# A change to a kernel

A Trainium2 kernel in raw Bass. Each change is traced through the code before it is run; then its result is given, and at the end why.

## The inputs

From the reference program:

~~~python
D_MODEL = 1024
BATCH = 1
SEQ = 256
DEPTH = 1
DEC_BATCH = 8
DEC_SEQ = 4
PAST_LEN = 1024
PAGE_SIZE = 128
SSD_HEADS = 16
SSD_HEAD_DIM = 64
SSD_INNER = SSD_HEADS * SSD_HEAD_DIM
SSD_GROUPS = 2
SSD_STATE = 128
SSD_CONV = 4
SSD_CHUNK = 128
CONV_DIM = SSD_INNER + 2 * SSD_GROUPS * SSD_STATE
ATT_HEADS = 8
ATT_HEAD_DIM = 64
ATT_WIDTH = ATT_HEADS * ATT_HEAD_DIM
DILATED_PATTERNS = ((128, 1), (512, 4), (2048, 16))
MAX_WINDOW = 2048
ATT_BLOCK = 128
MIX_WIDTH = SSD_INNER + ATT_WIDTH
IN_WIDTH = SSD_INNER + CONV_DIM + SSD_HEADS + 3 * ATT_WIDTH
N_EXPERTS = 32
TOP_K = 4
D_EXPERT = D_MODEL
SWIGLU_LIMIT = 7.0
SWIGLU_ALPHA = 1.702
MOE_BLOCK = 128
NORM_EPS = 1e-5
kernel_name = 'hymba_ssd_dilated_swa_moe_step'
_drawn_inputs = setup_inputs
def setup_inputs(seed: int = 0) -> dict:
    key = jax.random.key(seed)
    ks = jax.random.split(key, 24)
    f32 = jnp.float32
    buf = min(MAX_WINDOW, PAST_LEN)
    def nrm(k, shape, scale):
        return scale * jax.random.normal(k, shape, f32)
    dt0 = jnp.exp(jax.random.uniform(ks[7], (DEPTH, SSD_HEADS), f32, math.log(1e-3), math.log(1e-1)))
    return {
        'x_prompt': nrm(ks[0], (BATCH, SEQ, D_MODEL), 1.0),
        'x_sample': nrm(ks[1], (DEC_BATCH, DEC_SEQ, D_MODEL), 1.0),
        'state_conv': nrm(ks[2], (DEPTH, DEC_BATCH, SSD_CONV - 1, CONV_DIM), 1.0),
        'state_ssm': nrm(ks[3], (DEPTH, DEC_BATCH, SSD_HEADS, SSD_HEAD_DIM, SSD_STATE), 0.5),
        'cache_win_k': nrm(ks[4], (DEPTH, DEC_BATCH, buf, ATT_HEADS, ATT_HEAD_DIM), 1.0),
        'cache_win_v': nrm(ks[5], (DEPTH, DEC_BATCH, buf, ATT_HEADS, ATT_HEAD_DIM), 1.0),
        'norm_mix': 1.0 + nrm(ks[6], (DEPTH, D_MODEL), 0.02),
        'w_in': nrm(ks[8], (DEPTH, D_MODEL, IN_WIDTH), D_MODEL ** -0.5),
        'conv_w': nrm(ks[9], (DEPTH, SSD_CONV, CONV_DIM), SSD_CONV ** -0.5),
        'conv_b': nrm(ks[10], (DEPTH, CONV_DIM), 0.02),
        'dt_bias': dt0 + jnp.log(-jnp.expm1(-dt0)),
        'a_log': jnp.log(jax.random.uniform(ks[11], (DEPTH, SSD_HEADS), f32, 1.0, 16.0)),
        'd_skip': 1.0 + nrm(ks[12], (DEPTH, SSD_HEADS), 0.1),
        'ssd_norm': 1.0 + nrm(ks[13], (DEPTH, SSD_INNER), 0.02),
        'att_norm': 1.0 + nrm(ks[14], (DEPTH, ATT_WIDTH), 0.02),
        'w_out': nrm(ks[15], (DEPTH, MIX_WIDTH, D_MODEL), MIX_WIDTH ** -0.5),
        'norm_ffn': 1.0 + nrm(ks[16], (DEPTH, D_MODEL), 0.02),
        'router_w': nrm(ks[17], (DEPTH, D_MODEL, N_EXPERTS), D_MODEL ** -0.5),
        'router_b': nrm(ks[18], (DEPTH, N_EXPERTS), 0.01),
        'w1': nrm(ks[19], (DEPTH, N_EXPERTS, D_MODEL, 2 * D_EXPERT), D_MODEL ** -0.5),
        'b1': nrm(ks[20], (DEPTH, N_EXPERTS, 2 * D_EXPERT), 0.01),
        'w2': nrm(ks[21], (DEPTH, N_EXPERTS, D_EXPERT, D_MODEL), D_EXPERT ** -0.5),
        'b2': nrm(ks[22], (DEPTH, N_EXPERTS, D_MODEL), 0.01),
        'norm_final': 1.0 + nrm(ks[23], (D_MODEL,), 0.02),
    }
def setup_inputs(seed=0):
    import zlib
    import numpy as np
    out = dict(_drawn_inputs(seed))
    spreads = {}
    factors = {'b1': 8.0, 'b2': 8.0, 'norm_final': 2.903}
    for name, (base, spread) in spreads.items():
        noise = np.random.default_rng([zlib.crc32(name.encode()), seed]).standard_normal(out[name].shape)
        drawn = base * np.exp(spread * noise) if base else spread * noise
        out[name] = __import__('jax').numpy.asarray(drawn.astype(out[name].dtype))
    for name, factor in factors.items():
        out[name] = (out[name] * factor).astype(out[name].dtype)
    return out
~~~

## The kernel

This version passes the check below. Parts that the changes do not touch are left out, as marked.

~~~python
from contextlib import ExitStack
import numpy as np
import concourse.bass as bass
from concourse import mybir
F32 = mybir.dt.float32
BF16 = mybir.dt.bfloat16
I32 = mybir.dt.int32
U32 = mybir.dt.uint32
ALU = mybir.AluOpType
ACT = mybir.ActivationFunctionType
AX_X = mybir.AxisListType.X
P = 128
D = 1024
KT = D // P
SEQ = 256
DB, DT = 8, 4
NS = DB * DT
TOK = SEQ + NS
ROWS = [P, P, NS]
PAST = 1024
H, HP, N = 16, 64, 128
SSD = H * HP
G = 2
CONV = 4
CD = SSD + 2 * G * N
CT = CD // P
AH, AE = 8, 64
AW = AH * AE
MIX = SSD + AW
IN_W = SSD + CD + H + 3 * AW
NE, TOPK = 32, 4
PAIRS = NE // 2
F2 = 2 * D
LIMIT, ALPHA, EPS = 7.0, 1.702, 1e-5
PATTERNS = ((128, 1), (512, 4), (2048, 16))
NEG = -1e30
C = 64
MAX_PASS = -(-TOK // C)
SLOT = 2048
RING = 12
MIX_RING = 5
# ... lines 42 to 45 left out
TILES = ([("q", i, Q0 + i * P) for i in range(4)] + [("k", i, K0 + i * P) for i in range(4)]
         + [("v", i, V0 + i * P) for i in range(4)] + [("x", i, X0 + i * P) for i in range(CT)]
         + [("z", i, Z0 + i * P) for i in range(8)])
NT = len(TILES)
NAT = [n for n, (kind, i, _) in enumerate(TILES) if kind in "kvz" or (kind == "x" and i < 10)]
XP = 3 + SEQ + DB * (3 + DT)
XS0 = 3 + SEQ
XC = XP - 3
def shape_constants():
    parts, at, pos = [], {}, 0
    def put(name, a):
        nonlocal pos
        a = np.asarray(a, np.float32)
        full = np.zeros((P, a.shape[1]), np.float32)
        full[:a.shape[0]] = a
        parts.append(full)
        at[name] = (pos, a.shape[1])
        pos += a.shape[1]
# ... lines 64 to 69 left out
    put("slot", np.tile(r % C, (P, 1)))
# ... lines 71 to 75 left out
    put("expert", np.tile(np.arange(NE), (P, 1)))
    put("expert_row", (r[:, None] % NE) == np.arange(NE + 2)[None, :])
    put("thresholds", np.tile(C * np.arange(1, MAX_PASS), (P, 1)))
    put("seq_of", (s[:, None] // DT) == np.arange(DB)[None, :])
    put("half", (r[:, None] // HP) == np.arange(2)[None, :])
    put("seq_cols", np.tile(((s[None, :] // DT) == np.arange(DB)[:, None]).reshape(1, -1), (P, 1)))
# ... lines 82 to 87 left out
    def bias(h, d):
        count = sum(((d >= 0) & (d % dil == 0) & (d // dil <= w // dil)).astype(np.float64)
                    for w, dil in PATTERNS)
        return np.where(count > 0, -slopes[h] * d + np.log(np.maximum(count, 1)), NEG)
# ... lines 92 to 104 left out
CONSTS, CONST_AT, BIAS_OLD, BIAS_PROMPT = shape_constants()
def mixer_steps():
    steps, nat = [], 0
    def proj(n):
        steps.append(("proj", n))
    def back(last):
        nonlocal nat
        if nat < len(NAT) and NAT[nat] <= last:
            steps.append(("nat", nat))
            nat += 1
# ... lines 115 to 152 left out
STEPS = mixer_steps()
NAT_ON_DVE = [i for i in range(len(NAT)) if i < 8 and i % 2 == 0]
NAT_ON_ACT = [i for i in range(len(NAT)) if i not in NAT_ON_DVE]
def ring_items():
    items = []
    for kind, i in STEPS:
        if kind == "proj" and i % 2 == 1:
            items.append(("w_in", i - 1))
        if kind == "ktrans":
            items += [("k", i, 0), ("k", i, 1)]
        if kind == "pv":
            items += [("v", i, 0), ("v", i, 1)]
    return items + [("w_out", i) for i in range(MIX // P // 2)]
ITEMS = ring_items()
ITEM_AT = {item: n for n, item in enumerate(ITEMS)}
def hymba_step(nc, a, o):
    ctx = ExitStack()
    with ctx:
        sems = {}
        def sem(name):
            if name not in sems:
                sems[name] = ctx.enter_context(nc.semaphore(name))
            return sems[name]
        ring = ctx.enter_context(nc.sbuf_tensor("ring", [P, RING * SLOT], F32))
        WORDS = 28500
        own = ctx.enter_context(nc.sbuf_tensor("own", [P, WORDS], F32))
        ps = ctx.enter_context(nc.psum_tensor("ps", [P, 8, 512], F32))
        used = [0]
        def take(words):
            used[0] += words
            assert used[0] <= WORDS, used[0]
            return own[:, used[0] - words:used[0]]
        def sub(region, start, words):
            return region[:, start:start + words]
        def d3(ap, b):
            return ap.rearrange("p (a b) -> p a b", b=b)
        def d4(ap, b, c):
            return ap.rearrange("p (a b c) -> p a b c", b=b, c=c)
        consts = take(CONSTS.shape[1])
        def const(name, rows=P):
            start, n = CONST_AT[name]
            return consts[0:rows, start:start + n]
        ident = const("ident")
        h = d3(take(3 * D), D)
        r_xn = take(3 * D)
        xn = d3(r_xn, D)
# ... lines 199 to 201 left out
        r_xbcP = take(CT * XP)
# ... lines 203 to 210 left out
        r_z = take(3 * SSD)
# ... lines 212 to 220 left out
        vecs = take(28)
        bvec = take(80)
        stat = take(64)
# ... lines 224 to 229 left out
        def work_take(words):
            wk[0] += words
            assert wk[0] <= (RING - MIX_RING) * SLOT
            return work[:, wk[0] - words:wk[0]]
# ... lines 234 to 265 left out
        GM = sub(r_v, SSD, 2 * P)
        CTm = [sub(r_xnT, G * DB * N, DB * NS), sub(r_v, SSD + 2 * P, DB * NS)]
        ex = [r_small[:, 48 * i:48 * i + 48] for i in range(2)]
        edx = r_small[:, 96:160]
        squares = sub(r_qk, 1024 + SSD, 256).bitcast(BF16)
        xT = sub(r_xbcP, 0, 512)
        S1 = d3(sub(r_xbcP, 512, 3 * 2 * C), 2 * C)
        S2 = d3(sub(r_xbcP, 896, 3 * 2 * C), 2 * C)
        sel = d3(sub(r_xbcP, 1280, C).bitcast(BF16), C)
        GT = sub(r_xbcP, 1344, TOK)
        xg, xl, sg, gg = (sub(r_xbcP, 1632 + i * 512, 512) for i in range(4))
        gT = sub(r_v, 0, 512)
        ysb = sub(r_v, 512, D)
# ... lines 279 to 297 left out
        def le(c):
            return const("le") if c < 2 else const("le_s", NS)
        def gt(c):
            return const("gt") if c < 2 else const("gt_s", NS)
        def same(c):
            return const("ones") if c < 2 else const("same_s", NS)
        def cols(c):
            return slice(P * c, P * c + ROWS[c])
        def stat2(hd, which):
            return st4[:, 8 * which + hd:8 * which + hd + 1]
        block = ctx.enter_context(nc.Block())
        def slot(n):
            return ring[:, n * SLOT:(n + 1) * SLOT]
        def mix_full(eng, item):
            n = ITEM_AT[item]
            eng.wait_ge(sem(f"slot_full{n % MIX_RING}"), 16 * (n // MIX_RING + 1))
        MIX_LOADS = [len([n for n in range(len(ITEMS)) if n % MIX_RING == s]) for s in range(MIX_RING)]
        def moe_slot(j):
            return (MIX_RING + j) % RING
        def moe_base(s):
            return 16 * MIX_LOADS[s] if s < MIX_RING else 0
        def wait_proj_out(eng, n):
            if n % 2 == 0:
                eng.wait_ge(sem("proj_out_act"), n // 2 + 1)
            else:
                eng.wait_ge(sem("proj_out_dve"), n // 2 + 1)
        def wait_nat_out(eng, i):
            if i in NAT_ON_DVE:
                eng.wait_ge(sem("nat_out_dve"), NAT_ON_DVE.index(i) + 1)
            else:
                eng.wait_ge(sem("nat_out_act"), NAT_ON_ACT.index(i) + 1)
        UT = [n for n in NAT if TILES[n][0] in "vz"]
# ... lines 330 to 383 left out
            def expert_loads(e, it):
                for j in range(RING):
                    s = moe_slot(j)
                    sp.wait_ge(sem("expert_slot_used"), it * RING + (j + 1))
                    if j < KT:
                        dst, src = slot(s), w1[bass.ds(e, 1), j].rearrange("e p c -> p (e c)")
                    else:
                        k2 = 2 * (j - KT)
                        dst, src = d3(slot(s), D), w2[bass.ds(e, 1), :, k2:k2 + 2].rearrange("e p k c -> p (e k) c")
                    sp.dma_start(dst, src).then_inc(sem(f"slot_full{s}"), 16)
# ... lines 394 to 439 left out
            def decays_in(batch):
                c, hb = batch // 4, batch % 4
                n = ROWS[c]
                if batch >= 2:
                    pool.wait_ge(sem("seg_ps"), batch - 1)
                nc.gpsimd.tensor_tensor(
                    dAm[batch % 2].rearrange("p (h s) -> p h s", h=4)[0:n, :, 0:n],
                    gt(c).unsqueeze(1).broadcast_to([n, 4, n]),
                    dA[0:n, 16 * c + 4 * hb:16 * c + 4 * hb + 4].unsqueeze(2).broadcast_to([n, 4, n]),
                    ALU.mult).then_inc(sem("dAm_ready"), 1)
            def gated(c):
                n = ROWS[c]
                pool.wait_ge(sem("z_ready"), c + 1)
                pool.wait_ge(sem("yd_out"), c + 1)
                nc.gpsimd.tensor_tensor(y[0:n, c, :], y[0:n, c, :], z[0:n, c, :], ALU.mult).then_inc(sem("yz_ready"), 1)
# ... lines 455 to 511 left out
        def _(act):
            def square_sums(i):
                n = ROWS[i]
                nc.scalar.activation(xn[0:n, i, :], h[0:n, i, :], ACT.Square, scale=D ** -0.5, accum_out=stat[0:n, i:i + 1]).then_inc(sem("ss_ready"), 1)
            def norm_rows(call):
                act.wait_ge(sem("ss_ready"), 3 * call + 3)
                nc.scalar.activation(stat[:, 16:19], stat[:, 0:3], ACT.Sqrt, bias=stat[:, 60:61]).then_inc(sem("rt_ready"), 1)
                if call < 2:
                    act.wait_ge(sem("rstd_ready"), call + 1)
                    nc.scalar.activation(xn[:, 0, :], h[:, 0, :], ACT.Copy, scale=stat[:, 20:21]).then_inc(sem("xn_ready"), 1)
            def xT_evac(call, g0):
                for k in range(1, KT, 2):
                    act.wait_ge(sem("xnT_ps"), call * KT + k + 1)
                    nc.scalar.activation(xnT[:, k, :], ps[:, k % 4, 0:TOK], ACT.Copy, scale=vecs[:, g0 + k:g0 + k + 1]).then_inc(sem("xnT_act"), 1)
# ... lines 526 to 597 left out
            def chunk_sums(c):
                n = ROWS[c]
                act.wait_ge(sem("yz_ready"), c + 1)
                for g in range(G):
                    if 2 * c + g:
                        act.wait_ge(sem("y_sums"), 2 * c + g)
                    nc.scalar.activation(squares[0:n], y[0:n, c, 512 * g:512 * g + 512], ACT.Square, scale=512 ** -0.5,
                                         accum_out=stat[0:n, 2 * c + g:2 * c + g + 1]).then_inc(sem("y_sums"), 1)
# ... lines 606 to 626 left out
            for b in range(0, DB, 2):
                act.wait_ge(sem("stT_ps"), b + 1)
                if b:
                    act.wait_ge(sem("yo_s_ps"), b - 1)
                nc.scalar.activation(stT[0], ps[:, 0:2, :].rearrange("p a b -> p (a b)"), ACT.Copy).then_inc(sem("stT_act"), 1)
                if b == 2:
                    chunk_sums(1)
# ... lines 634 to 644 left out
            act.wait_ge(sem("mix_ss"), 1)
            nc.scalar.activation(dts[:, 0:9], stat[:, 0:9], ACT.Sqrt).then_inc(sem("mix_rt"), 1)
            act.wait_ge(sem("mix_rstd"), 1)
            for g in range(G):
                nc.scalar.activation(y[:, 0, 512 * g:512 * g + 512], y[:, 0, 512 * g:512 * g + 512], ACT.Copy, scale=dts[:, 16 + g:17 + g])
            nc.scalar.activation(att[:, 0, :], att[:, 0, :], ACT.Copy, scale=dts[:, 22:23]).then_inc(sem("mix_ready"), 1)
            for k in range(1, 12, 2):
                act.wait_ge(sem("mixT_ps"), k + 1)
                nc.scalar.activation(mixT[:, k, :], ps[:, k % 4, 0:TOK], ACT.Copy, scale=vecs[:, 16 + k:17 + k]).then_inc(sem("mixT_act"), 1)
            for count, i in enumerate((2, 1)):
                act.wait_ge(sem("h_mixed"), count + 1)
                square_sums(i)
            xT_evac(1, 8)
            act.wait_ge(sem("h_mixed"), 3)
            square_sums(0)
            act.wait_ge(sem("router_ps"), 1)
            nc.scalar.activation(partial, ps[:, 4, 0:TOK], ACT.Copy).then_inc(sem("router_act"), 1)
            norm_rows(1)
            act.wait_ge(sem("router_dve"), 1)
            nc.scalar.activation(e4, e4, ACT.Exp).then_inc(sem("router_act"), 1)
            act.wait_ge(sem("moe_free"), 1)
            act.wait_ge(sem("router_ps"), 4)
            nc.scalar.activation(GT[0:NE], ps[0:NE, 5, 0:TOK], ACT.Copy).then_inc(sem("GT_ready"), 1)
            act.wait_ge(sem("passes_ready"), 1)
            npass = act.value_load(passes_i, min_val=1, max_val=MAX_PASS)
            with act.Fori(0, npass) as p:
                with act.Fori(0, PAIRS) as pair:
                    pt = p * PAIRS + pair
                    for u in range(2):
                        act.wait_ge(sem("glu_ready"), 2 * pt + (u + 1))
                        nc.scalar.activation(sg, xg, ACT.Sigmoid, scale=ALPHA).then_inc(sem("sig_ready"), 1)
                        act.wait_ge(sem("gT_ps"), 2 * pt + (u + 1))
                        nc.scalar.activation(gT, ps[:, 5 * u, :], ACT.Copy).then_inc(sem("gT_ready"), 1)
                        if u == 0:
                            act.wait_ge(sem("GT_ps"), pt + 2)
                            nc.scalar.activation(GT, ps[:, 3, 0:TOK], ACT.Copy).then_inc(sem("GT_ready"), 1)
                        act.wait_ge(sem("expert_slot_used"), 2 * RING * pt + (2 + u) * RING)
                        for half in range(2):
                            nc.scalar.activation(ysb[C * u:C * u + C, 512 * half:512 * half + 512],
                                                 ps[C * half:C * half + C, 4, :], ACT.Copy).then_inc(sem("ysb_ready"), 1)
            total = npass * (4 * PAIRS)
            for i, count in ((2, 6), (1, 7), (0, 8)):
                act.wait_ge(sem("comb_read"), total + count)
                square_sums(i)
            norm_rows(2)
        @block.vector
        def _(dve):
            chain = [0]
            def link(ins):
                chain[0] += 1
                ins.then_inc(sem("dve_link"), 1)
                dve.wait_ge(sem("dve_link"), chain[0])
            def both(bank):
                return ps[:, bank:bank + 2, :].rearrange("p a b -> p (a b)")
            def row_scales(call):
                dve.wait_ge(sem("rt_ready"), call + 1)
                nc.vector.reciprocal(stat[:, 20:23], stat[:, 16:19]).then_inc(sem("rstd_ready"), 1)
                dve.wait_ge(sem("rstd_ready"), call + 1)
            def scale_rows():
                for i in (1, 2):
                    n = ROWS[i]
                    nc.vector.tensor_scalar(xn[0:n, i, :], h[0:n, i, :], stat[0:n, 20 + i:21 + i], None, ALU.mult).then_inc(sem("xn_ready"), 1)
            def xT_evac(call, g0):
                for k in range(0, KT, 2):
                    dve.wait_ge(sem("xnT_ps"), call * KT + k + 1)
                    nc.vector.tensor_scalar(xnT[:, k, :], ps[:, k % 4, 0:TOK], vecs[:, g0 + k:g0 + k + 1], None, ALU.mult).then_inc(sem("xnT_dve"), 1)
            dve.wait_ge(zeroed, 3)
            dve.wait_ge(sem("x_in"), 32)
            nc.vector.tensor_tensor_reduce(xn[:, 1, :], h[:, 1, :], h[:, 1, :], 1.0 / D, 0.0, ALU.mult, ALU.add, stat[:, 1:2]).then_inc(sem("ss_ready"), 1)
            dve.wait_ge(sem("vecs_to_lanes"), 1)
            nc.vector.tensor_copy(vecs, ps[:, 7, 0:28]).then_inc(sem("vecs_ready"), 1)
            nc.vector.tensor_copy(bvec, ps[:, 7, 32:112]).then_inc(sem("vecs_ready"), 1)
            row_scales(0)
# ... lines 718 to 864 left out
            def chunk_start(c):
                n = ROWS[c]
                dve.wait_ge(sem("gram_ps"), c + 1)
                if c:
                    dve.wait_ge(sem("M_ready"), 4 * c)
                if c == 2:
                    dve.wait_ge(sem("Xd_ready"), 1)
                link(nc.vector.tensor_tensor(d3(GM, P)[0:n, :, 0:n], d3(ps[:, 0, 0:2 * P], P)[0:n, :, 0:n],
                                             le(c).unsqueeze(1).broadcast_to([n, G, n]), ALU.mult))
                e = ex[c % 2]
                link(nc.vector.tensor_copy(e[0:n, 16:48], ps[0:n, 1, 0:32]))
                nc.vector.tensor_tensor(e[0:n, 0:16], e[0:n, 32:48], e[0:n, 16:32], ALU.subtract).then_inc(sem("cs_ready"), 1)
            def weights(batch):
                c, hb = batch // 4, batch % 4
                n = ROWS[c]
                dve.wait_ge(sem("L_ready"), batch + 1)
                if batch >= 2:
                    dve.wait_ge(sem("yd_ps"), batch - 1)
                nc.vector.tensor_tensor(d3(Mb[batch % 2], P)[0:n, :, 0:n], d3(Lb[batch % 2], P)[0:n, :, 0:n],
                                        GM[0:n, (hb // 2) * P:(hb // 2) * P + n].unsqueeze(1).broadcast_to([n, 4, n]),
                                        ALU.mult).then_inc(sem("M_ready"), 1)
            def add_carried(c):
                n = ROWS[c]
                dve.wait_ge(sem("DX_ready"), c + 1)
                dve.wait_ge(sem("yo_ps"), c)
                dve.wait_ge(sem("ex_ready"), c + 1)
                for g in range(G):
                    src = ps[0:n, 6 + g, :] if c == 1 else ps[NS * g:NS * g + NS, 6, :]
                    nc.vector.tensor_tensor(d3(tmp1[0:n, 512 * g:512 * g + 512], HP), d3(src, HP),
                                            ex[c % 2][0:n, 16 + 8 * g:24 + 8 * g].unsqueeze(2).broadcast_to([n, 8, HP]), ALU.mult).then_inc(sem("yo_out"), 1)
                dve.wait_ge(sem("yo_out"), 2 * c)
                link(nc.vector.tensor_tensor(y[0:n, c, :], y[0:n, c, :], tmp1[0:n], ALU.add))
            def add_diagonal(c):
                n = ROWS[c]
                dve.wait_ge(sem("DX_ready"), c + 1)
                dve.wait_ge(sem("yd_ps"), 4 * c + 4)
                nc.vector.tensor_tensor(y[0:n, c, :], y[0:n, c, :], both(4)[0:n], ALU.add).then_inc(sem("yd_out"), 1)
# ... lines 902 to 926 left out
            def new_state(j):
                if j % 2 == 0:
                    dve.wait_ge(sem("decayed"), j // 2 + 1)
                else:
                    dve.wait_ge(sem("decayed_act"), j // 2 + 2)
                dve.wait_ge(sem("fs_ps"), j + 1)
                nc.vector.tensor_tensor(state[:, :, j, :], state[:, :, j, :], d3(both(2 * (j % 4)), N), ALU.add).then_inc(sem("state_new"), 1)
# ... lines 934 to 969 left out
            for i in range(3):
                ins = nc.vector.max_index(idx8[:, i, :].bitcast(U32), top8[:, i, :], logit[:, i, :])
            nc.vector.tensor_tensor(e4, top8[:, :, 0:TOPK], top8[:, :, 0:1].broadcast_to([P, 3, TOPK]), ALU.subtract).then_inc(sem("router_dve"), 1)
            dve.wait_ge(sem("router_dve"), 1)
            link(nc.vector.tensor_copy(idxf, idx8.bitcast(U32)))
# ... lines 975 to 993 left out
            nc.vector.tensor_scalar(posm, posm, -1.0, None, ALU.add).then_inc(sem("pos_shifted"), 1)
            nc.vector.tensor_copy(stat[:, 28:29], stat[:, 0:1]).then_inc(sem("hid_read"), 1)
            nc.vector.tensor_copy(stat[:, 29:30], stat[:, 0:1]).then_inc(sem("comb_read"), 4)
            nc.vector.tensor_copy(stat[:, 30:31], stat[:, 0:1]).then_inc(sem("xT_ready"), 1)
            dve.wait_ge(sem("passes_ready"), 1)
            def add_outputs():
                nc.vector.tensor_tensor(h[0:NS, 2, 0:512], h[0:NS, 2, 0:512], ps[0:NS, 5, :], ALU.add).then_inc(sem("comb_read"), 1)
                nc.vector.tensor_tensor(h[0:NS, 2, 512:D], h[0:NS, 2, 512:D], ps[NS:2 * NS, 5, :], ALU.add).then_inc(sem("comb_read"), 1)
                nc.vector.tensor_tensor(h[:, 1, :], h[:, 1, :], both(3), ALU.add).then_inc(sem("comb_read"), 1)
                nc.vector.tensor_tensor(h[:, 0, :], h[:, 0, :], both(6), ALU.add).then_inc(sem("comb_read"), 1)
            def pair_views(e, rows, tiles):
                n = tiles.stop - tiles.start
                shape = [rows, n, 2, C]
                places, weights = (t[0:rows, tiles, bass.ds(e, 2)].unsqueeze(3).broadcast_to(shape) for t in (posm, gate))
                s1, s2 = (t[0:rows, tiles].rearrange("p i (u c) -> p i u c", u=2) for t in (S1, S2))
                slots = const("slot", rows)[:, 0:C].unsqueeze(1).unsqueeze(1).broadcast_to(shape)
                return places, weights, slots, s1, s2
            def build_selections(e, builds):
                for rows, tiles in ((P, slice(0, 2)), (NS, slice(2, 3))):
                    places, _, slots, s1, _ = pair_views(e, rows, tiles)
                    nc.vector.tensor_tensor(s1, slots, places, ALU.is_equal).then_inc(sem("S_ready"), 1)
                dve.wait_ge(sem("S_ready"), 4 * builds + 2)
                for rows, tiles in ((P, slice(0, 2)), (NS, slice(2, 3))):
                    _, weights, _, s1, s2 = pair_views(e, rows, tiles)
                    nc.vector.tensor_tensor(s2, s1, weights, ALU.mult).then_inc(sem("S_ready"), 1)
            def build_b1_rows(e):
                nc.vector.tensor_copy(sel[0:96], const("expert_row", 96)[:, bass.ds(e, 2)].unsqueeze(2).broadcast_to([96, 2, C])).then_inc(sem("sel_ready"), 1)
            def expert_inputs(gathers, u):
                dve.wait_ge(sem("gather_ps"), gathers)
                nc.vector.tensor_tensor(d3(xT, C), d3(ps[:, 5 * u, :], C), vecs[:, 8:16].unsqueeze(2).broadcast_to([P, KT, C]), ALU.mult).then_inc(sem("xT_ready"), 1)
            dve.wait_ge(sem("moe_free"), 1)
            npass = dve.value_load(passes_i, min_val=1, max_val=MAX_PASS)
            with dve.Fori(0, npass) as p:
                dve.wait_ge(sem("pos_shifted"), p + 1)
                dve.wait_ge(sem("gather_ps"), p * (NE + 1) + 1)
                dve.wait_ge(sem("GT_ps"), p * PAIRS + 1)
                dve.wait_ge(sem("hid_read"), p * NE + 1)
                build_selections(0, p * (PAIRS + 1))
                build_b1_rows(0)
                expert_inputs(p * (NE + 1) + 2, 0)
                with dve.Fori(0, PAIRS) as pair:
                    pt = p * PAIRS + pair
                    for u in range(2):
                        et = 2 * pt + u
                        dve.wait_ge(sem("expert_slot_used"), 2 * RING * pt + (RING * u + RING + KT))
                        hid = d3(both(1), 2)
                        nc.vector.tensor_scalar(xg, hid[:, :, 0], LIMIT, None, ALU.min).then_inc(sem("glu_ready"), 1)
                        nc.vector.tensor_scalar(xl, hid[:, :, 1], -LIMIT, LIMIT, ALU.max, ALU.min).then_inc(sem("hid_read"), 1)
                        dve.wait_ge(sem("hid_read"), et + 2)
                        nc.vector.scalar_tensor_tensor(xl, xl, 1.0, xg, ALU.add, ALU.mult).then_inc(sem("lin_glu"), 1)
                        dve.wait_ge(sem("lin_glu"), et + 1)
                        dve.wait_ge(sem("sig_ready"), et + 1)
                        nc.vector.tensor_tensor(gg, xl, sg, ALU.mult).then_inc(sem("g_ready"), 1)
                        if u == 0:
                            dve.wait_ge(sem("comb_ps"), pt + 1)
                            dve.wait_ge(sem("comb_read"), 4 * pt + 4)
                            add_outputs()
                        expert_inputs(p * (NE + 1) + 2 * pair + (3 + u), 1 - u)
                        if u == 0:
                            dve.wait_ge(sem("GT_ps"), pt + 2)
                            build_selections(2 * pair + 2, p * (PAIRS + 1) + pair + 1)
                        else:
                            build_b1_rows(2 * pair + 2)
                nc.vector.tensor_scalar(posm, posm, float(-C), None, ALU.add).then_inc(sem("pos_shifted"), 1)
            dve.wait_ge(sem("comb_ps"), npass * PAIRS + 1)
            dve.wait_ge(sem("comb_read"), npass * (4 * PAIRS) + 4)
            add_outputs()
            dve.wait_ge(sem("comb_read"), npass * (4 * PAIRS) + 8)
            row_scales(2)
            dve.wait_ge(sem("nfin_in"), 16)
            for i in range(3):
                n = ROWS[i]
                nc.vector.scalar_tensor_tensor(h[0:n, i, :], h[0:n, i, :], stat[0:n, 20 + i:21 + i], nfin[0:n], ALU.mult, ALU.mult).then_inc(sem("y_final"), 1)
        @block.tensor
        def _(pe):
            pe.wait_ge(sem("const_in"), 16)
            pe.wait_ge(sem("vec_in"), 16 * 8)
            nc.tensor.transpose(ps[:, 7, 0:28], rows_small[0:28, 0:P], ident[0:28, 0:28])
            nc.tensor.matmul(ps[:, 7, 32:112], const("ones")[0:1, :], rows_small[0:1, P:P + 80], start=True, stop=True).then_inc(sem("vecs_to_lanes"), 1)
            def transposed_tokens(call):
                if call == 0:
# ... lines 1075 to 1225 left out
            def gram(c):
                n = ROWS[c]
                if c:
                    pe.wait_ge(sem("cs_ready"), c)
                for g in range(G):
                    nc.tensor.matmul(ps[0:n, 0, g * P:g * P + n], xbcT[:, 8 + g, cols(c)], xbcT[:, 10 + g, cols(c)], start=True, stop=True)
                nc.tensor.matmul(ps[0:n, 1, 0:H], le(c), dA[0:n, H * c:H * c + H], start=True, stop=True)
                nc.tensor.matmul(ps[0:n, 1, H:2 * H], same(c), dA[0:n, H * c:H * c + H], start=True, stop=True).then_inc(sem("gram_ps"), 1)
            def log_decays(batch):
                n = ROWS[batch // 4]
                pe.wait_ge(sem("dAm_ready"), batch + 1)
                if batch >= 2:
                    pe.wait_ge(sem("L_ready"), batch - 1)
                for u in range(4):
                    last = nc.tensor.matmul(ps[0:n, 2 + batch % 2, u * P:u * P + n], d3(dAm[batch % 2], P)[0:n, u, 0:n], le(batch // 4), start=True, stop=True)
                last.then_inc(sem("seg_ps"), 1)
            def diagonal(batch):
                c = batch // 4
                n = ROWS[c]
                pe.wait_ge(sem("M_ready"), batch + 1)
                pe.wait_ge(sem("X_ready"), c + 1)
                if batch % 4 == 0 and c:
                    pe.wait_ge(sem("yd_out"), c)
                for u in range(4):
                    hd = 4 * (batch % 4) + u
                    last = nc.tensor.matmul(ps[0:n, 4 + hd // 8, (hd % 8) * HP:(hd % 8 + 1) * HP], d3(Mb[batch % 2], P)[0:n, u, 0:n],
                                            xs[0:n, c, hd * HP:(hd + 1) * HP], start=True, stop=True)
                last.then_inc(sem("yd_ps"), 1)
            def chunk_state(c):
                pe.wait_ge(sem("Xd_ready"), c + 1)
                for g in range(G):
                    last = nc.tensor.matmul(ps[:, 6 + g, :], Bn[:, c, g * N:(g + 1) * N], Xd[c][:, 512 * g:512 * g + 512], start=True, stop=True)
                last.then_inc(sem("st_ps"), 1)
# ... lines 1259 to 1284 left out
            def old_state(b):
                if b >= 2:
                    pe.wait_ge(sem("stT_dve" if b % 2 else "stT_act"), b // 2)
                for j in range(8):
                    last = nc.tensor.transpose(ps[:, 2 * (b % 2) + j // 4, (j % 4) * P:(j % 4 + 1) * P], state[:, b, j, :], ident)
                last.then_inc(sem("stT_ps"), 1)
# ... lines 1291 to 1368 left out
            for c in range(3):
                n = ROWS[c]
                last = nc.tensor.matmul(ps[0:1, 3, 3 * NE:4 * NE], const("ones", n)[:, 0:1], mask[0:n, c, :], start=(c == 0), stop=(c == 2))
                if c < 2:
                    last.then_inc(sem(("gather_ps", "GT_ps")[c]), 1)
            last.then_inc(sem("router_ps"), 1)
            pe.wait_ge(sem("router_dve"), 3)
            for c in range(3):
                n = ROWS[c]
                last = nc.tensor.transpose(ps[0:NE, 5, cols(c)], gate[0:n, c, 0:NE], ident[0:n, 0:n])
            last.then_inc(sem("router_ps"), 1)
            def combine():
                for half in range(2):
                    nc.tensor.matmul(ps[NS * half:NS * half + NS, 5, :], GT[:, cols(2)], ysb[:, 512 * half:512 * half + 512], start=True, stop=True)
                for c, bank in ((1, 3), (0, 6)):
                    for half in range(2):
                        last = nc.tensor.matmul(ps[:, bank + half, :], GT[:, cols(c)], ysb[:, 512 * half:512 * half + 512], start=True, stop=True)
                last.then_inc(sem("comb_ps"), 1)
            def gather(u, ks):
                for k in ks:
                    for c in range(3):
                        n = ROWS[c]
                        last = nc.tensor.matmul(ps[:, 5 * u, k * C:(k + 1) * C], xn[0:n, c, k * P:(k + 1) * P], S1[0:n, c, C * u:C * u + C], start=(c == 0), stop=(c == 2))
                if ks[-1] == KT - 1:
                    last.then_inc(sem("gather_ps"), 1)
            pe.wait_ge(sem("b2_in"), 16)
            pe.wait_ge(sem("xn_ready"), 6)
            pe.wait_ge(sem("moe_free"), 1)
            pe.wait_ge(sem("passes_ready"), 1)
            npass = pe.value_load(passes_i, min_val=1, max_val=MAX_PASS)
            with pe.Fori(0, npass) as p:
                pe.wait_ge(sem("S_ready"), p * (4 * PAIRS + 4) + 2)
                pe.wait_ge(sem("xT_ready"), p * (NE + 1) + 1)
                gather(0, range(KT))
                with pe.Fori(0, PAIRS) as pair:
                    pt = p * PAIRS + pair
                    for u in range(2):
                        et = 2 * pt + u
                        if u == 0:
                            pe.wait_ge(sem("sel_ready"), p * (PAIRS + 1) + pair + 1)
                        pe.wait_ge(sem("hid_read"), et + 1)
                        for m in range(2):
                            for half in range(2):
                                last = nc.tensor.matmul(ps[C * half:C * half + C, 1 + m, :], sel[0:96, u], b1p[0:96, D * half + 512 * m:D * half + 512 * m + 512], start=True, stop=False)
                        pe.wait_ge(sem("xT_ready"), p * (NE + 1) + 2 * pair + (2 + u))
                        for k in range(KT):
                            s = moe_slot(k)
                            pe.wait_ge(sem(f"slot_full{s}"), 32 * pt + (16 * u + moe_base(s) + 16))
                            for m in range(2):
                                for half in range(2):
                                    last = nc.tensor.matmul(ps[C * half:C * half + C, 1 + m, :], xT[:, k * C:(k + 1) * C],
                                                            slot(s)[:, D * half + 512 * m:D * half + 512 * m + 512], start=False, stop=(k == KT - 1))
                            last.then_inc(sem("expert_slot_used"), 1)
                        if u == 0:
                            pe.wait_ge(sem("GT_ready"), pt + 1)
                            pe.wait_ge(sem("ysb_ready"), 4 * pt + 1)
                            pe.wait_ge(sem("comb_read"), 4 * pt + 4)
                            combine()
                        else:
                            pe.wait_ge(sem("S_ready"), p * (4 * PAIRS + 4) + 4 * pair + 6)
                            gather(0, range(5))
                        pe.wait_ge(sem("g_ready"), et + 1)
                        for j in range(4):
                            last = nc.tensor.transpose(ps[:, 5 * u, j * P:(j + 1) * P], gg[:, j * P:(j + 1) * P], ident)
                        last.then_inc(sem("gT_ps"), 1)
                        if u == 0:
                            pe.wait_ge(sem("comb_read"), 4 * pt + 6)
                            gather(1, range(KT))
                            pe.wait_ge(sem("comb_read"), 4 * pt + 7)
                            pe.wait_ge(sem("S_ready"), p * (4 * PAIRS + 4) + 4 * pair + 4)
                            for c in range(3):
                                n = ROWS[c]
                                last = nc.tensor.transpose(ps[:, 3, cols(c)], S2[0:n, c, :], ident[0:n, 0:n])
                            last.then_inc(sem("GT_ps"), 1)
                        else:
                            gather(0, range(5, KT))
                            pe.wait_ge(sem("ysb_ready"), 4 * pt + 3)
                        pe.wait_ge(sem("gT_ready"), et + 1)
                        for k in range(KT):
                            s = moe_slot(KT + k // 2)
                            if k % 2 == 0:
                                pe.wait_ge(sem(f"slot_full{s}"), 32 * pt + (16 * u + moe_base(s) + 16))
                            for half in range(2):
                                last = nc.tensor.matmul(ps[C * half:C * half + C, 4, :], gT[:, (k % 4) * P + C * (k // 4):(k % 4) * P + C * (k // 4) + C],
                                                        slot(s)[:, D * (k % 2) + 512 * half:D * (k % 2) + 512 * half + 512], start=(k == 0), stop=(k == KT - 1))
                            if k % 2 == 1:
                                last.then_inc(sem("expert_slot_used"), 1)
            pe.wait_ge(sem("GT_ready"), npass * PAIRS + 1)
            pe.wait_ge(sem("ysb_ready"), npass * (4 * PAIRS) + 1)
            pe.wait_ge(sem("comb_read"), npass * (4 * PAIRS) + 4)
            combine()
INPUTS = ["x_prompt", "x_sample", "state_conv", "state_ssm", "cache_win_k", "cache_win_v", "norm_mix", "w_in", "conv_w", "conv_b",
          "dt_bias", "a_log", "d_skip", "ssd_norm", "att_norm", "w_out", "norm_ffn", "router_w", "router_b", "w1", "b1", "w2", "b2", "norm_final"]
OUTPUTS = [("y_prompt", (SEQ, D), (1, SEQ, D)), ("y_sample", (NS, D), (DB, DT, D)),
           ("conv_prompt", (3, CD), (1, 1, 3, CD)), ("ssm_prompt", (H, HP, N), (1, 1, H, HP, N)),
# ... lines 1464 to 1466 left out
def kernel(**inputs):
    from concourse import bacc
    from concourse.bass_utils import run_bass_kernel_spmd
    nc = bacc.Bacc("TRN2", target_bir_lowering=False, num_devices=1)
    arrays = {name: np.ascontiguousarray(inputs[name]) for name in INPUTS}
    arrays |= {"consts": CONSTS, "bias_old": BIAS_OLD, "bias_prompt": BIAS_PROMPT}
    a = {n: nc.dram_tensor("in_" + n, v.shape, mybir.dt.from_np(v.dtype), kind="ExternalInput").ap() for n, v in arrays.items()}
    o = {n: nc.dram_tensor("out_" + n, shape, F32, kind="ExternalOutput").ap() for n, shape, _ in OUTPUTS}
    hymba_step(nc, a, o)
    r = run_bass_kernel_spmd(nc, [{"in_" + n: v for n, v in arrays.items()}], core_ids=[0])
    return tuple(r.results[0]["out_" + n].reshape(full) for n, _, full in OUTPUTS)
~~~

## The check

Each version is built for the chip and then run in the instruction-level simulator with its race detector on. The run must end, and the outputs must be finite and agree with the reference within bounds. A version can fail by a data race, a semaphore race, a deadlock, NaN or inf, wrong values, a read of memory that it has not written, or a refusal by the build. The simulator fills memory that was never written with NaN and refuses most reads of bytes that still belong to an earlier tile. The race detector takes semaphore waits and drains, with what follows from them, as order. Queue order serves between TensorE's matmuls and transposes, except in the row-tile case below; on another engine it does not order a compute instruction's write after an earlier compute instruction's read, whatever the distance. It also counts as data races, when nothing orders them, two engines on one PSUM bank and 32-partition quadrant, reads included; two matmuls from different row tiles of one tiling mode into one bank and quadrant; and two Pool instructions in which different Q7 cores both read or both write the same 16 partitions, the cores being counted from each operand's start partition. A wait on an engine's compute instruction covers its earlier compute instructions. Most reads of SBUF or PSUM bytes last written under another tensor's name are refused, padding included.

## Change 1, to the kernel above

~~~diff
--- before.py
+++ after.py
@@ -268,7 +268,8 @@
         ex = [r_small[:, 48 * i:48 * i + 48] for i in range(2)]
         edx = r_small[:, 96:160]
         squares = sub(r_qk, 1024 + SSD, 256).bitcast(BF16)
-        xT = sub(r_xbcP, 0, 512)
+        xT = d3(sub(r_z, F2 // 2, D), 2 * C)
+        xg_nat = sub(r_z, F2 // 2 + D, D)
         S1 = d3(sub(r_xbcP, 512, 3 * 2 * C), 2 * C)
         S2 = d3(sub(r_xbcP, 896, 3 * 2 * C), 2 * C)
         sel = d3(sub(r_xbcP, 1280, C).bitcast(BF16), C)
@@ -667,14 +668,20 @@
             nc.scalar.activation(GT[0:NE], ps[0:NE, 5, 0:TOK], ACT.Copy).then_inc(sem("GT_ready"), 1)
             act.wait_ge(sem("passes_ready"), 1)
             npass = act.value_load(passes_i, min_val=1, max_val=MAX_PASS)
+            def evacuate_gather(gathers):
+                act.wait_ge(sem("gather_ps"), gathers)
+                nc.scalar.activation(xg_nat[:, 0:512], ps[:, 6, :], ACT.Copy).then_inc(sem("gather_act"), 1)
             with act.Fori(0, npass) as p:
+                evacuate_gather(p * (2 * PAIRS + 2) + 1)
                 with act.Fori(0, PAIRS) as pair:
                     pt = p * PAIRS + pair
                     for u in range(2):
                         act.wait_ge(sem("glu_ready"), 2 * pt + (u + 1))
                         nc.scalar.activation(sg, xg, ACT.Sigmoid, scale=ALPHA).then_inc(sem("sig_ready"), 1)
+                        if u == 1:
+                            evacuate_gather(p * (2 * PAIRS + 2) + 2 * pair + 3)
                         act.wait_ge(sem("gT_ps"), 2 * pt + (u + 1))
-                        nc.scalar.activation(gT, ps[:, 5 * u, :], ACT.Copy).then_inc(sem("gT_ready"), 1)
+                        nc.scalar.activation(gT, ps[:, 0, :], ACT.Copy).then_inc(sem("gT_ready"), 1)
                         if u == 0:
                             act.wait_ge(sem("GT_ps"), pt + 2)
                             nc.scalar.activation(GT, ps[:, 3, 0:TOK], ACT.Copy).then_inc(sem("GT_ready"), 1)
@@ -683,7 +690,7 @@
                             nc.scalar.activation(ysb[C * u:C * u + C, 512 * half:512 * half + 512],
                                                  ps[C * half:C * half + C, 4, :], ACT.Copy).then_inc(sem("ysb_ready"), 1)
             total = npass * (4 * PAIRS)
-            for i, count in ((2, 6), (1, 7), (0, 8)):
+            for i, count in ((0, 5), (2, 7), (1, 8)):
                 act.wait_ge(sem("comb_read"), total + count)
                 square_sums(i)
             norm_rows(2)
@@ -994,13 +1001,14 @@
             nc.vector.tensor_scalar(posm, posm, -1.0, None, ALU.add).then_inc(sem("pos_shifted"), 1)
             nc.vector.tensor_copy(stat[:, 28:29], stat[:, 0:1]).then_inc(sem("hid_read"), 1)
             nc.vector.tensor_copy(stat[:, 29:30], stat[:, 0:1]).then_inc(sem("comb_read"), 4)
-            nc.vector.tensor_copy(stat[:, 30:31], stat[:, 0:1]).then_inc(sem("xT_ready"), 1)
             dve.wait_ge(sem("passes_ready"), 1)
-            def add_outputs():
+            def add_outputs(combines):
+                dve.wait_ge(sem("comb_ps"), combines + 1)
+                nc.vector.tensor_tensor(h[:, 0, :], h[:, 0, :], both(6), ALU.add).then_inc(sem("comb_read"), 1)
                 nc.vector.tensor_tensor(h[0:NS, 2, 0:512], h[0:NS, 2, 0:512], ps[0:NS, 5, :], ALU.add).then_inc(sem("comb_read"), 1)
                 nc.vector.tensor_tensor(h[0:NS, 2, 512:D], h[0:NS, 2, 512:D], ps[NS:2 * NS, 5, :], ALU.add).then_inc(sem("comb_read"), 1)
-                nc.vector.tensor_tensor(h[:, 1, :], h[:, 1, :], both(3), ALU.add).then_inc(sem("comb_read"), 1)
-                nc.vector.tensor_tensor(h[:, 0, :], h[:, 0, :], both(6), ALU.add).then_inc(sem("comb_read"), 1)
+                dve.wait_ge(sem("comb_ps"), combines + 2)
+                nc.vector.tensor_tensor(h[:, 1, :], h[:, 1, :], both(1), ALU.add).then_inc(sem("comb_read"), 1)
             def pair_views(e, rows, tiles):
                 n = tiles.stop - tiles.start
                 shape = [rows, n, 2, C]
@@ -1018,19 +1026,20 @@
                     nc.vector.tensor_tensor(s2, s1, weights, ALU.mult).then_inc(sem("S_ready"), 1)
             def build_b1_rows(e):
                 nc.vector.tensor_copy(sel[0:96], const("expert_row", 96)[:, bass.ds(e, 2)].unsqueeze(2).broadcast_to([96, 2, C])).then_inc(sem("sel_ready"), 1)
-            def expert_inputs(gathers, u):
-                dve.wait_ge(sem("gather_ps"), gathers)
-                nc.vector.tensor_tensor(d3(xT, C), d3(ps[:, 5 * u, :], C), vecs[:, 8:16].unsqueeze(2).broadcast_to([P, KT, C]), ALU.mult).then_inc(sem("xT_ready"), 1)
+            def expert_inputs(gathers):
+                dve.wait_ge(sem("gather_ps"), 2 * gathers)
+                nc.vector.tensor_copy(xg_nat[:, 512:D], ps[:, 7, :]).then_inc(sem("gather_dve"), 1)
+                for half in range(2):
+                    dve.wait_ge(sem("xT_ps"), 2 * gathers - 1 + half)
+                    nc.vector.tensor_tensor(xT[:, 4 * half:4 * half + 4, :], d3(ps[:, 3 + 2 * half, :], 2 * C),
+                                            vecs[:, 8 + 4 * half:12 + 4 * half].unsqueeze(2).broadcast_to([P, 4, 2 * C]), ALU.mult).then_inc(sem("xT_ready"), 1)
             dve.wait_ge(sem("moe_free"), 1)
             npass = dve.value_load(passes_i, min_val=1, max_val=MAX_PASS)
             with dve.Fori(0, npass) as p:
                 dve.wait_ge(sem("pos_shifted"), p + 1)
-                dve.wait_ge(sem("gather_ps"), p * (NE + 1) + 1)
-                dve.wait_ge(sem("GT_ps"), p * PAIRS + 1)
-                dve.wait_ge(sem("hid_read"), p * NE + 1)
                 build_selections(0, p * (PAIRS + 1))
                 build_b1_rows(0)
-                expert_inputs(p * (NE + 1) + 2, 0)
+                expert_inputs(p * (PAIRS + 1) + 1)
                 with dve.Fori(0, PAIRS) as pair:
                     pt = p * PAIRS + pair
                     for u in range(2):
@@ -1045,19 +1054,16 @@
                         dve.wait_ge(sem("sig_ready"), et + 1)
                         nc.vector.tensor_tensor(gg, xl, sg, ALU.mult).then_inc(sem("g_ready"), 1)
                         if u == 0:
-                            dve.wait_ge(sem("comb_ps"), pt + 1)
                             dve.wait_ge(sem("comb_read"), 4 * pt + 4)
-                            add_outputs()
-                        expert_inputs(p * (NE + 1) + 2 * pair + (3 + u), 1 - u)
-                        if u == 0:
+                            add_outputs(2 * pt)
                             dve.wait_ge(sem("GT_ps"), pt + 2)
                             build_selections(2 * pair + 2, p * (PAIRS + 1) + pair + 1)
                         else:
+                            expert_inputs(p * (PAIRS + 1) + pair + 2)
                             build_b1_rows(2 * pair + 2)
                 nc.vector.tensor_scalar(posm, posm, float(-C), None, ALU.add).then_inc(sem("pos_shifted"), 1)
-            dve.wait_ge(sem("comb_ps"), npass * PAIRS + 1)
             dve.wait_ge(sem("comb_read"), npass * (4 * PAIRS) + 4)
-            add_outputs()
+            add_outputs(npass * (2 * PAIRS))
             dve.wait_ge(sem("comb_read"), npass * (4 * PAIRS) + 8)
             row_scales(2)
             dve.wait_ge(sem("nfin_in"), 16)
@@ -1369,8 +1375,8 @@
             for c in range(3):
                 n = ROWS[c]
                 last = nc.tensor.matmul(ps[0:1, 3, 3 * NE:4 * NE], const("ones", n)[:, 0:1], mask[0:n, c, :], start=(c == 0), stop=(c == 2))
-                if c < 2:
-                    last.then_inc(sem(("gather_ps", "GT_ps")[c]), 1)
+                if c == 1:
+                    last.then_inc(sem("GT_ps"), 1)
             last.then_inc(sem("router_ps"), 1)
             pe.wait_ge(sem("router_dve"), 3)
             for c in range(3):
@@ -1379,18 +1385,26 @@
             last.then_inc(sem("router_ps"), 1)
             def combine():
                 for half in range(2):
-                    nc.tensor.matmul(ps[NS * half:NS * half + NS, 5, :], GT[:, cols(2)], ysb[:, 512 * half:512 * half + 512], start=True, stop=True)
-                for c, bank in ((1, 3), (0, 6)):
-                    for half in range(2):
-                        last = nc.tensor.matmul(ps[:, bank + half, :], GT[:, cols(c)], ysb[:, 512 * half:512 * half + 512], start=True, stop=True)
+                    nc.tensor.matmul(ps[:, 6 + half, :], GT[:, cols(0)], ysb[:, 512 * half:512 * half + 512], start=True, stop=True)
+                for half in range(2):
+                    last = nc.tensor.matmul(ps[NS * half:NS * half + NS, 5, :], GT[:, cols(2)], ysb[:, 512 * half:512 * half + 512], start=True, stop=True)
                 last.then_inc(sem("comb_ps"), 1)
-            def gather(u, ks):
-                for k in ks:
+            def combine_middle():
+                for half in range(2):
+                    last = nc.tensor.matmul(ps[:, 1 + half, :], GT[:, cols(1)], ysb[:, 512 * half:512 * half + 512], start=True, stop=True)
+                last.then_inc(sem("comb_ps"), 1)
+            def gather():
+                for half in range(2):
                     for c in range(3):
                         n = ROWS[c]
-                        last = nc.tensor.matmul(ps[:, 5 * u, k * C:(k + 1) * C], xn[0:n, c, k * P:(k + 1) * P], S1[0:n, c, C * u:C * u + C], start=(c == 0), stop=(c == 2))
-                if ks[-1] == KT - 1:
+                        last = nc.tensor.matmul(ps[:, 6 + half, :], S1[0:n, c, :], xn[0:n, c, 512 * half:512 * half + 512], start=(c == 0), stop=(c == 2))
                     last.then_inc(sem("gather_ps"), 1)
+            def inputs_to_lanes(gathers):
+                for half in range(2):
+                    pe.wait_ge(sem(("gather_act", "gather_dve")[half]), gathers)
+                    for j in range(4):
+                        last = nc.tensor.transpose(ps[:, 3 + 2 * half, j * P:(j + 1) * P], xg_nat[:, (4 * half + j) * P:(4 * half + j + 1) * P], ident)
+                    last.then_inc(sem("xT_ps"), 1)
             pe.wait_ge(sem("b2_in"), 16)
             pe.wait_ge(sem("xn_ready"), 6)
             pe.wait_ge(sem("moe_free"), 1)
@@ -1398,25 +1412,30 @@
             npass = pe.value_load(passes_i, min_val=1, max_val=MAX_PASS)
             with pe.Fori(0, npass) as p:
                 pe.wait_ge(sem("S_ready"), p * (4 * PAIRS + 4) + 2)
-                pe.wait_ge(sem("xT_ready"), p * (NE + 1) + 1)
-                gather(0, range(KT))
+                pe.wait_ge(sem("comb_read"), p * (4 * PAIRS) + 4)
+                gather()
+                pe.wait_ge(sem("GT_ready"), p * PAIRS + 1)
+                inputs_to_lanes(p * (PAIRS + 1) + 1)
                 with pe.Fori(0, PAIRS) as pair:
                     pt = p * PAIRS + pair
                     for u in range(2):
                         et = 2 * pt + u
                         if u == 0:
                             pe.wait_ge(sem("sel_ready"), p * (PAIRS + 1) + pair + 1)
+                        else:
+                            pe.wait_ge(sem("comb_read"), 4 * pt + 8)
                         pe.wait_ge(sem("hid_read"), et + 1)
                         for m in range(2):
                             for half in range(2):
                                 last = nc.tensor.matmul(ps[C * half:C * half + C, 1 + m, :], sel[0:96, u], b1p[0:96, D * half + 512 * m:D * half + 512 * m + 512], start=True, stop=False)
-                        pe.wait_ge(sem("xT_ready"), p * (NE + 1) + 2 * pair + (2 + u))
+                        if u == 0:
+                            pe.wait_ge(sem("xT_ready"), p * (2 * PAIRS + 2) + 2 * pair + 2)
                         for k in range(KT):
                             s = moe_slot(k)
                             pe.wait_ge(sem(f"slot_full{s}"), 32 * pt + (16 * u + moe_base(s) + 16))
                             for m in range(2):
                                 for half in range(2):
-                                    last = nc.tensor.matmul(ps[C * half:C * half + C, 1 + m, :], xT[:, k * C:(k + 1) * C],
+                                    last = nc.tensor.matmul(ps[C * half:C * half + C, 1 + m, :], xT[:, k, C * u:C * u + C],
                                                             slot(s)[:, D * half + 512 * m:D * half + 512 * m + 512], start=False, stop=(k == KT - 1))
                             last.then_inc(sem("expert_slot_used"), 1)
                         if u == 0:
@@ -1424,24 +1443,24 @@
                             pe.wait_ge(sem("ysb_ready"), 4 * pt + 1)
                             pe.wait_ge(sem("comb_read"), 4 * pt + 4)
                             combine()
+                            pe.wait_ge(sem("hid_read"), et + 2)
+                            combine_middle()
                         else:
                             pe.wait_ge(sem("S_ready"), p * (4 * PAIRS + 4) + 4 * pair + 6)
-                            gather(0, range(5))
+                            gather()
                         pe.wait_ge(sem("g_ready"), et + 1)
                         for j in range(4):
-                            last = nc.tensor.transpose(ps[:, 5 * u, j * P:(j + 1) * P], gg[:, j * P:(j + 1) * P], ident)
+                            last = nc.tensor.transpose(ps[:, 0, j * P:(j + 1) * P], gg[:, j * P:(j + 1) * P], ident)
                         last.then_inc(sem("gT_ps"), 1)
                         if u == 0:
-                            pe.wait_ge(sem("comb_read"), 4 * pt + 6)
-                            gather(1, range(KT))
-                            pe.wait_ge(sem("comb_read"), 4 * pt + 7)
                             pe.wait_ge(sem("S_ready"), p * (4 * PAIRS + 4) + 4 * pair + 4)
                             for c in range(3):
                                 n = ROWS[c]
                                 last = nc.tensor.transpose(ps[:, 3, cols(c)], S2[0:n, c, :], ident[0:n, 0:n])
                             last.then_inc(sem("GT_ps"), 1)
                         else:
-                            gather(0, range(5, KT))
+                            pe.wait_ge(sem("GT_ready"), pt + 2)
+                            inputs_to_lanes(p * (PAIRS + 1) + pair + 2)
                             pe.wait_ge(sem("ysb_ready"), 4 * pt + 3)
                         pe.wait_ge(sem("gT_ready"), et + 1)
                         for k in range(KT):
@@ -1456,7 +1475,9 @@
             pe.wait_ge(sem("GT_ready"), npass * PAIRS + 1)
             pe.wait_ge(sem("ysb_ready"), npass * (4 * PAIRS) + 1)
             pe.wait_ge(sem("comb_read"), npass * (4 * PAIRS) + 4)
+            pe.wait_ge(sem("xT_ready"), npass * (2 * PAIRS + 2))
             combine()
+            combine_middle()
 INPUTS = ["x_prompt", "x_sample", "state_conv", "state_ssm", "cache_win_k", "cache_win_v", "norm_mix", "w_in", "conv_w", "conv_b",
           "dt_bias", "a_log", "d_skip", "ssd_norm", "att_norm", "w_out", "norm_ffn", "router_w", "router_b", "w1", "b1", "w2", "b2", "norm_final"]
 OUTPUTS = [("y_prompt", (SEQ, D), (1, SEQ, D)), ("y_sample", (NS, D), (DB, DT, D)),
~~~

### Trace

1. Hunks in order.
 - Views: `xT` moves to `sub(r_z, F2 // 2, D)` as [128, 8, 128]; new `xg_nat` at `sub(r_z, F2 // 2 + D, D)`.
 - Act: `evacuate_gather` (bank 6 to `xg_nat[:, 0:512]`, `gather_act`); the gT copy always reads bank 0; final `square_sums` order becomes 0, 2, 1.
 - DVE: initial `xT_ready` increment removed; `add_outputs` takes `comb_ps` counts and reads banks 6-7, 5, 1-2; `expert_inputs` runs once per pair; three prologue waits removed.
 - PE: router marker on `gather_ps` removed; `combine` split (6, 7, 5, then 1, 2); `gather` emits [slots, d] into 6, 7; `inputs_to_lanes` transposes into 3, 5; new waits.

2. Space and legality. `r_z` holds 3*SSD = 3072 words. `xT` takes 1024..2047 and `xg_nat` 2048..3071, exactly to the end. The other views of `r_z` in the MoE phase are left out. `F2 // 2` = 1024 words would fit a 2048-wide bf16 `b1p` below, but that placement is not printed. Each new matmul writes at most 512 fp32 columns in one bank, the limit the Trainium skill's PSUM page gives. Act and DVE may read PSUM, each op has one PSUM tensor input, and SBUF is the target of the copies.

3. Layout. `gather` contracts tokens: lhsT `S1[0:n, c, :]` is [n, 128], rhs [n, 512], so rows are 64u+c slots. Transposing block k gives [d, slots]; bank 3 holds k 0..3 and bank 5 k 4..7. `vecs[:, 8 + 4 * half:12 + 4 * half]` matches. The expert matmul takes `xT[:, k, C * u:C * u + C]`. Values agree. All 128 rows and 1024 columns of `xg_nat` are written before the transposes: Act the low half, DVE the high half.

4. Counts. There are 17 gathers per pass at 2 increments each, 34 = 2*PAIRS+2. Pass 0: Act waits 1, DVE 2. Pair 0, u=1: Act waits 3, DVE 2*2 = 4. Pair 15: Act waits 33, DVE 34. Pass 1 begins at 35 and 36. `xT_ps`: DVE waits 1, 2, then 3, 4, ending at 33, 34. `xT_ready`: PE waits 2 at pair 0, 32 at pair 15, 36 at pass 1 pair 0. `comb_ps`: 2 per pair, `add_outputs(2 * pt)` waits 1 and 2, then 3 and 4; finally 32*npass+1 and +2. `comb_read` stays 4 per pair over an initial 4. All agree. Each of these semaphores has a single incrementing engine, so no different producer can meet a wait.

5. Could bank 6 or 7 be overwritten early? In u=0 `combine` follows `inputs_to_lanes`, which waited on `gather_act` and `gather_dve`. In u=1 `gather` follows `pe.wait_ge(sem("comb_read"), 4 * pt + 8)`, by which DVE has read 6-7. In the first pass's prologue `comb_read` 4 serves; before a later pass's, the last `inputs_to_lanes` waited on `gather_act` and `gather_dve`. Closed.

6. Could banks 1-2 collide between `combine_middle` and the hidden reads? It waits `hid_read` et+2. That increment sits on the `xl` read, and the earlier `xg` read is covered by it. The u=1 bias matmuls wait for `comb_read` 4pt+8, the last of the four additions. At the end the u=1 `g_ready` wait already follows the last hidden read. Closed.

7. Bank 3 has three uses. The u=0 transposes of `S2` come after the `xT_ready` wait, so the DVE read of both input halves is over. At u=1 `pe.wait_ge(sem("GT_ready"), pt + 2)` precedes `inputs_to_lanes`, so Act has read GT. For pass 1's prologue, half 0 waits only on Act: is the previous dummy `xT` read by DVE finished? The gather before it waited on `S_ready` 68p+2, incremented by a DVE build issued after that read, which covers it. Bank 3's first-pass router readers are partly left out; the initial `comb_read` increment is issued by DVE after its printed router work, and PE waits for 4.

8. Bank 5: `combine` in u=0 follows `xT_ready`; u=1 transposes follow `comb_read` 4pt+8; the final `combine` has the added wait for `xT_ready` 34*npass. For the first pass, `GT_ready` 1 closes the Act read of the router transpose. Bank 0: u=1's gT transposes come after u=0's `gT_ready` wait, and the next pair's after u=1's. These hold.

9. SBUF reuse. DVE rewrites `xT` at u=1 after waiting `expert_slot_used` 24pt+32, all mm1 of u=1, the last readers. Act and DVE rewrite `xg_nat` only after a later gather's `gather_ps`, which covers earlier PE transposes. GT is rewritten after `GT_ps`, behind `combine_middle` on PE; `ysb` after mm2, also behind it. `z`'s old readers in `r_z` end with `gated`, whose `yz_ready` feeds the mixer output long before.

10. Removed DVE prologue waits. Does a new `S1` write race with the previous dummy gather? `expert_inputs` at pair 15 u=1 waited for all 34. Does it race with DVE's own earlier `s2` read of `S1`? Queue order alone would not do. `dve.wait_ge(sem("pos_shifted"), p + 1)` is on a later DVE instruction and covers it; u=1's `hid_read` wait already does too. `S2`'s last PE read was covered by `GT_ps`. The `sel` reader was covered by `expert_slot_used`. In pass 0, `passes_ready` and `moe_free` stand before.

11. Deadlock, pair 0. PE runs mm1 u=0, `combine`, then waits `hid_read` 2; DVE supplies it from `expert_slot_used`. DVE forms gg after Act's sigmoid, then needs `comb_ps` 1 and 2, which PE gives without needing anything later from DVE. `GT_ps` 2 needs `S_ready` 4, from the prologue build. DVE builds to `S_ready` 6; PE u=1 needs `comb_read` 8, then gathers. Act evacuates after the u=1 sigmoid and before its `gT_ps` wait, and PE has issued both the gather and the gT transposes by then; `gather_dve` follows gg. No cycle. The last pair feeds the dummy gather the same way.

12. Tail. DVE adds h0 (total+5), h2 (+6, +7), h1 (+8); Act waits 5, 7, 8 for 0, 2, 1. `square_sums` overwrites `xn`; the final `comb_ps` behind those waits covers all gathers reading it.

13. Weighing: no fault is found. The riskiest access is the prologue's write to bank 3 in a second pass, closed through `S_ready`. The remaining uncertainty is the unprinted occupants of `r_z`. The forecast is a pass.

Verdict before the run: it passes the check (chance of passing: 87 in 100).

### Result

The version passed the check. It also gave the right result on a Trainium2 chip.

## Why change 1 passed

A near version failed with a data race:

~~~text
PsumBankConflict: PSUM bank conflict (core 0): PE WRITE(ps) and the earlier DVE READ(ps) both use PSUM bank 5, partitions 0-31, and nothing orders them: the earlier instruction is DVE instruction #734 and engine PE is only synchronized with DVE instructions through #732.
Prior Instruction I-2069 : DVE TensorTensor wait:S[xT_ps]>=R[DVE_tmp_2060] out=[dt.float32@own_set+21244:[[28500, 128], [1, 512]]] in=[dt.float32@ps_set+2560:[[4096, 128], [1, 512]], dt.float32@own_set+27364:[[28500, 128], [1, 4], [0, 128]]] op=AluOpType.mult  update:S[xT_ready]++1
[cut]
~~~

From that version to this one:

~~~diff
--- before.py
+++ after.py
@@ -1476,4 +1476,5 @@
             pe.wait_ge(sem("ysb_ready"), npass * (4 * PAIRS) + 1)
             pe.wait_ge(sem("comb_read"), npass * (4 * PAIRS) + 4)
+            pe.wait_ge(sem("xT_ready"), npass * (2 * PAIRS + 2))
             combine()
             combine_middle()
~~~

The easiest place to break is the tail. The last trip's `expert_inputs` still reads bank 5 on DVE, through `d3(ps[:, 3 + 2 * half, :], 2 * C)` with half 1, while PE leaves the loop and writes bank 5 in the final `combine()`. No trip follows whose `xT_ready` wait would order them. The other tail waits do not reach that read: `comb_read` at npass * 64 + 4 comes from the last trip's `add_outputs`, which DVE issues before that `expert_inputs`; the last trip's `GT_ready` and `ysb_ready` increments are Act's, and nothing that Act has waited for by then, directly or through PE, follows that read.

The line that holds is `pe.wait_ge(sem("xT_ready"), npass * (2 * PAIRS + 2))`. With 17 gathers per pass and two increments each, 34 * npass is reached only by the last half-1 multiply.

The near version lacks exactly this line. Its message names the DVE read: `ps_set+2560` is 5 * 512, bank 5, with `update:S[xT_ready]++1`. Partitions 0-31 fit the `ps[NS * half:NS * half + NS, 5, :]` write at half 0. PE's instruction is cut from the message, but the added line orders only what PE issues after it, and of that only the final `combine()` writes bank 5.

The rule comes from the check and the message: two engines on one bank and quadrant need an order, reads included. The Trainium skill's PSUM page calls TensorE write against VectorE read there a collision.

The trace in hindsight. The forecast was right. Step 8 decided it, in one clause: "the final `combine` has the added wait for `xT_ready` 34*npass", and 2 * 16 + 2 is 34. It did not say why the other tail waits fall short, and step 13 ranked bank 3 as riskiest instead of this place.

Step 11 is false where it says PE "has issued both the gather and the gT transposes by then": the evacuation waits only for `gather_ps` 3 at pair 0, while the transposes still wait for `g_ready`, which the sigmoid merely enables. No cycle follows.

Steps 2, 7 and 9 rested on left-out lines for other views of `r_z`, earlier bank 3 readers and old `z` readers. The pass settles these for the run.

To carry over. When a pipelined loop's last trip prepares inputs that no later trip consumes, check that the code after the loop waits for that trip's PSUM reads before writing the same bank and quadrant.
